# Row-maximum pass of the attention jobs: two heads share the PE array by row halves, with new key and query placement and SBUF bookkeeping

A Trainium2 kernel in Tile, reviewed for correctness before it was run.

## The reference

~~~python
import math
import jax
import jax.numpy as jnp
from jax import lax
import numpy as np
D_MODEL = 1024
BATCH = 1
SEQ = 128
DEPTH = 2
DEC_BATCH = 1
DEC_SEQ = 512
PAST_LEN = 128
GRID_W = 64
N_EVEN = (DEPTH + 1) // 2
N_ODD = DEPTH // 2
HEAD_DIM = 64
H_A = 8
QK_NOPE = 64
QK_ROPE = 32
V_A = 64
Q_LORA = 256
KV_LORA = 128
H_B = 4
DH_B = HEAD_DIM
H_C = 8
KV_C = 2
DH_C = HEAD_DIM
H_D = 8
DH_D = HEAD_DIM
NA_WIN_ROWS = 8
NA_WIN_COLS = 16
MIX_EVEN = H_A * V_A + H_B * 2 * DH_B
MIX_ODD = H_C * DH_C + H_D * DH_D
EVEN_SIZES = (Q_LORA, KV_LORA, QK_ROPE, H_B * 2 * DH_B, H_B * 2 * DH_B, H_B * 2 * DH_B)
ODD_SIZES = (H_C * DH_C, KV_C * DH_C, KV_C * DH_C, H_D * DH_D, H_D * DH_D, H_D * DH_D)
D_FF = 2816
CONV_WIDTH = 3
Q_BLOCK = 128
ROPE_THETA = 10000.0
EPS = 1e-6
NEG_INF = -1e30
kernel_name = "hybrid_mla_diff_gqa_natten_dit_step"
def rmsnorm(x, w):
    xf = x.astype(jnp.float32)
    y = xf * lax.rsqrt(jnp.mean(xf * xf, axis=-1, keepdims=True) + EPS)
    return (y * w.astype(jnp.float32)).astype(x.dtype)
def split_cols(z, sizes):
    return jnp.split(z, np.cumsum(sizes)[:-1].tolist(), axis=-1)
def adaln(cvec, w, b):
    m = jax.nn.silu(cvec) @ w + b
    return jnp.split(m, 6, axis=-1)
def modulate(x, shift, scale):
    return x * (1.0 + scale[:, None, :]) + shift[:, None, :]
def axial_rope_table(n_tokens, rot_dim):
    t = np.arange(n_tokens)
    n_freq = rot_dim // 4
    inv = 1.0 / (ROPE_THETA ** (np.arange(n_freq) / n_freq))
    ang = np.concatenate([(t // GRID_W)[:, None] * inv[None, :],
                          (t % GRID_W)[:, None] * inv[None, :]], axis=-1)
    return jnp.asarray(np.cos(ang), jnp.float32), jnp.asarray(np.sin(ang), jnp.float32)
def apply_rope(x, cos, sin):
    shape = (cos.shape[0],) + (1,) * (x.ndim - 3) + (cos.shape[1],)
    cos = cos.reshape(shape).astype(x.dtype)
    sin = sin.reshape(shape).astype(x.dtype)
    half = x.shape[-1] // 2
    x1, x2 = x[..., :half], x[..., half:]
    return jnp.concatenate([x1 * cos - x2 * sin, x1 * sin + x2 * cos], axis=-1)
def map_query_blocks(fn, q):
    b, s = q.shape[0], q.shape[1]
    nb = s // Q_BLOCK
    qb = jnp.moveaxis(q.reshape((b, nb, Q_BLOCK) + q.shape[2:]), 1, 0)
    out = jnp.moveaxis(lax.map(fn, qb), 0, 1)
    return out.reshape((b, s) + out.shape[3:])
def mla_attend(q, k_nope, k_pe, v):
    scale = (QK_NOPE + QK_ROPE) ** -0.5
    def block(qb):
        s = (jnp.einsum('bqhd,bthd->bhqt', qb[..., :QK_NOPE], k_nope)
             + jnp.einsum('bqhr,btr->bhqt', qb[..., QK_NOPE:], k_pe)).astype(jnp.float32) * scale
        p = jax.nn.softmax(s, axis=-1).astype(v.dtype)
        return jnp.einsum('bhqt,bthd->bqhd', p, v)
    return map_query_blocks(block, q)
def diff_attend(q, k, v, lam):
    scale = q.shape[-1] ** -0.5
    def block(qb):
        s = jnp.einsum('bqhcd,bthcd->bhcqt', qb, k).astype(jnp.float32) * scale
        p = jax.nn.softmax(s, axis=-1)
        a = (p[:, :, 0] - lam * p[:, :, 1]).astype(v.dtype)
        return jnp.einsum('bhqt,bthd->bqhd', a, v)
    return map_query_blocks(block, q)
def gqa_attend(q, k, v):
    scale = q.shape[-1] ** -0.5
    def block(qb):
        s = jnp.einsum('bqkgd,btkd->bkgqt', qb, k).astype(jnp.float32) * scale
        p = jax.nn.softmax(s, axis=-1).astype(v.dtype)
        return jnp.einsum('bkgqt,btkd->bqkgd', p, v)
    return map_query_blocks(block, q)
def neighbourhood_attend(q, k, v, k_ctx, v_ctx, rpb):
    b, s, h, dh = q.shape
    rows = s // GRID_W
    kr = min(NA_WIN_ROWS, rows)
    kc = NA_WIN_COLS
    r = np.arange(rows)
    rs = np.clip(r - kr // 2, 0, rows - kr)
    band = rs[:, None] + np.arange(kr)[None, :]
    col = np.arange(GRID_W)
    cs = np.clip(col - kc // 2, 0, GRID_W - kc)
    col_ok = (col[None, :] >= cs[:, None]) & (col[None, :] < cs[:, None] + kc)
    dr = band - r[:, None] + NA_WIN_ROWS - 1
    dc = np.clip(col[None, :] - col[:, None] + kc - 1, 0, 2 * kc - 2)
    bias = rpb[:, dr[:, None, :, None], dc[None, :, None, :]].astype(jnp.float32)
    scale = dh ** -0.5
    qg = q.reshape(b, rows, GRID_W, h, dh)
    kg = k.reshape(b, rows, GRID_W, h, dh)[:, band]
    vg = v.reshape(b, rows, GRID_W, h, dh)[:, band]
    s_loc = jnp.einsum('brqhd,brkwhd->bhrqkw', qg, kg).astype(jnp.float32) * scale + bias[None]
    s_loc = jnp.where(col_ok[None, None, None, :, None, :], s_loc, NEG_INF)
    s_ctx = jnp.einsum('brqhd,bthd->bhrqt', qg, k_ctx).astype(jnp.float32) * scale
    n_loc = kr * GRID_W
    sc = jnp.concatenate([s_loc.reshape(b, h, rows, GRID_W, n_loc), s_ctx], axis=-1)
    p = jax.nn.softmax(sc, axis=-1).astype(v.dtype)
    p_loc = p[..., :n_loc].reshape(b, h, rows, GRID_W, kr, GRID_W)
    p_ctx = p[..., n_loc:]
    out = (jnp.einsum('bhrqkw,brkwhd->brqhd', p_loc, vg)
           + jnp.einsum('bhrqt,bthd->brqhd', p_ctx, v_ctx))
    return out.reshape(b, s, h, dh)
def even_mixer(u, w_in, w_out, w_uq, q_norm_w, kv_norm_w, w_uk, w_uv, diff_lam, diff_subln_w,
               lam_init, ctx=None, rope=None):
    b, s, _ = u.shape
    cq, ckv, kpe, qd, kd, vd = split_cols(u @ w_in, EVEN_SIZES)
    q = (rmsnorm(cq, q_norm_w) @ w_uq).reshape(b, s, H_A, QK_NOPE + QK_ROPE)
    ckv = rmsnorm(ckv, kv_norm_w)
    qd = qd.reshape(b, s, H_B, 2, DH_B)
    kd = kd.reshape(b, s, H_B, 2 * DH_B)
    vd = vd.reshape(b, s, H_B, 2 * DH_B)
    state = (ckv, kpe, kd, vd)
    if ctx is None:
        ckv_all, kpe_all, kd_all, vd_all = state
    else:
        cos_a, sin_a, cos_h, sin_h = rope
        q = jnp.concatenate([q[..., :QK_NOPE], apply_rope(q[..., QK_NOPE:], cos_a, sin_a)], axis=-1)
        qd = apply_rope(qd, cos_h, sin_h)
        kd_rot = apply_rope(kd.reshape(b, s, H_B, 2, DH_B), cos_h, sin_h).reshape(b, s, H_B, 2 * DH_B)
        ckv_all = jnp.concatenate([ckv, ctx[0]], axis=1)
        kpe_all = jnp.concatenate([apply_rope(kpe, cos_a, sin_a), ctx[1]], axis=1)
        kd_all = jnp.concatenate([kd_rot, ctx[2]], axis=1)
        vd_all = jnp.concatenate([vd, ctx[3]], axis=1)
    t = ckv_all.shape[1]
    k_nope = (ckv_all @ w_uk).reshape(b, t, H_A, QK_NOPE)
    v_a = (ckv_all @ w_uv).reshape(b, t, H_A, V_A)
    o_a = mla_attend(q, k_nope, kpe_all, v_a)
    lf = diff_lam.astype(jnp.float32)
    lam = jnp.exp(jnp.sum(lf[0] * lf[1])) - jnp.exp(jnp.sum(lf[2] * lf[3])) + lam_init
    o_b = diff_attend(qd, kd_all.reshape(b, t, H_B, 2, DH_B), vd_all, lam)
    o_b = rmsnorm(o_b, diff_subln_w) * (1.0 - lam_init)
    o = jnp.concatenate([o_a.reshape(b, s, H_A * V_A), o_b.reshape(b, s, H_B * 2 * DH_B)], axis=-1)
    return o @ w_out, state
def odd_mixer(u, w_in, w_out, qk_norm_w, rpb, ctx=None, rope=None):
    b, s, _ = u.shape
    qc, kc, vc, qn, kn, vn = split_cols(u @ w_in, ODD_SIZES)
    qc = rmsnorm(qc.reshape(b, s, H_C, DH_C), qk_norm_w[0])
    kc = rmsnorm(kc.reshape(b, s, KV_C, DH_C), qk_norm_w[1])
    vc = vc.reshape(b, s, KV_C, DH_C)
    qn = qn.reshape(b, s, H_D, DH_D)
    kn = kn.reshape(b, s, H_D, DH_D)
    vn = vn.reshape(b, s, H_D, DH_D)
    state = (kc, vc, kn, vn)
    if ctx is None:
        o_c = gqa_attend(qc.reshape(b, s, KV_C, H_C // KV_C, DH_C), kc, vc)
        o_d = gqa_attend(qn[:, :, :, None], kn, vn)[:, :, :, 0]
    else:
        cos_h, sin_h = rope
        qc = apply_rope(qc, cos_h, sin_h)
        k_all = jnp.concatenate([apply_rope(kc, cos_h, sin_h), ctx[0]], axis=1)
        v_all = jnp.concatenate([vc, ctx[1]], axis=1)
        o_c = gqa_attend(qc.reshape(b, s, KV_C, H_C // KV_C, DH_C), k_all, v_all)
        o_d = neighbourhood_attend(qn, kn, vn, ctx[2], ctx[3], rpb)
    o = jnp.concatenate([o_c.reshape(b, s, H_C * DH_C), o_d.reshape(b, s, H_D * DH_D)], axis=-1)
    return o @ w_out, state
def conv_ffn(u, w_up, conv_w, conv_b, w_down):
    z = u @ w_up
    zp = jnp.pad(z, ((0, 0), (1, 1), (0, 0)))
    z = zp[:, :-2] * conv_w[0] + zp[:, 1:-1] * conv_w[1] + zp[:, 2:] * conv_w[2] + conv_b
    gate, val = jnp.split(z, 2, axis=-1)
    return (jax.nn.silu(gate) * val) @ w_down
def setup_inputs(seed: int = 0) -> dict:
    key = jax.random.key(seed)
    ks = iter(jax.random.split(key, 40))
    def nrm(shape, scale=1.0):
        return jax.random.normal(next(ks), shape, jnp.float32) * scale
    def gain(shape):
        return 1.0 + nrm(shape, 0.05)
    return {
        "x_prompt": nrm((BATCH, SEQ, D_MODEL)),
        "x_sample": nrm((DEC_BATCH, DEC_SEQ, D_MODEL)),
        "c": nrm((DEC_BATCH, D_MODEL)),
        "cache_mla_ckv": nrm((DEC_BATCH, N_EVEN, PAST_LEN, KV_LORA)),
        "cache_mla_kpe": nrm((DEC_BATCH, N_EVEN, PAST_LEN, QK_ROPE)),
        "cache_diff_k": nrm((DEC_BATCH, N_EVEN, PAST_LEN, H_B, 2 * DH_B)),
        "cache_diff_v": nrm((DEC_BATCH, N_EVEN, PAST_LEN, H_B, 2 * DH_B)),
        "cache_gqa_k": nrm((DEC_BATCH, N_ODD, PAST_LEN, KV_C, DH_C)),
        "cache_gqa_v": nrm((DEC_BATCH, N_ODD, PAST_LEN, KV_C, DH_C)),
        "cache_na_k": nrm((DEC_BATCH, N_ODD, PAST_LEN, H_D, DH_D)),
        "cache_na_v": nrm((DEC_BATCH, N_ODD, PAST_LEN, H_D, DH_D)),
        "c_ctx": nrm((D_MODEL,)),
        "norm_w": gain((DEPTH, 4, D_MODEL)),
        "w_mod": nrm((DEPTH, D_MODEL, 6 * D_MODEL), 0.5 * D_MODEL ** -0.5),
        "b_mod": nrm((DEPTH, 6 * D_MODEL), 0.01),
        "w_in_even": nrm((N_EVEN, D_MODEL, sum(EVEN_SIZES)), D_MODEL ** -0.5),
        "w_out_even": nrm((N_EVEN, MIX_EVEN, D_MODEL), MIX_EVEN ** -0.5),
        "w_uq": nrm((N_EVEN, Q_LORA, H_A * (QK_NOPE + QK_ROPE)), Q_LORA ** -0.5),
        "q_norm_w": gain((N_EVEN, Q_LORA)),
        "kv_norm_w": gain((N_EVEN, KV_LORA)),
        "w_uk": nrm((N_EVEN, KV_LORA, H_A * QK_NOPE), KV_LORA ** -0.5),
        "w_uv": nrm((N_EVEN, KV_LORA, H_A * V_A), KV_LORA ** -0.5),
        "diff_lam": nrm((N_EVEN, 4, DH_B), 0.1),
        "diff_subln_w": gain((N_EVEN, 2 * DH_B)),
        "w_in_odd": nrm((N_ODD, D_MODEL, sum(ODD_SIZES)), D_MODEL ** -0.5),
        "w_out_odd": nrm((N_ODD, MIX_ODD, D_MODEL), MIX_ODD ** -0.5),
        "qk_norm_w": gain((N_ODD, 2, DH_C)),
        "na_rpb": nrm((N_ODD, H_D, 2 * NA_WIN_ROWS - 1, 2 * NA_WIN_COLS - 1), 0.1),
        "w_up": nrm((DEPTH, D_MODEL, 2 * D_FF), D_MODEL ** -0.5),
        "conv_w": nrm((DEPTH, CONV_WIDTH, 2 * D_FF), CONV_WIDTH ** -0.5),
        "conv_b": nrm((DEPTH, 2 * D_FF), 0.01),
        "w_down": nrm((DEPTH, D_FF, D_MODEL), D_FF ** -0.5),
    }
def reference(x_prompt, x_sample, c, cache_mla_ckv, cache_mla_kpe, cache_diff_k, cache_diff_v,
              cache_gqa_k, cache_gqa_v, cache_na_k, cache_na_v, c_ctx, norm_w, w_mod, b_mod,
              w_in_even, w_out_even, w_uq, q_norm_w, kv_norm_w, w_uk, w_uv, diff_lam, diff_subln_w,
              w_in_odd, w_out_odd, qk_norm_w, na_rpb, w_up, conv_w, conv_b, w_down):
    n_lat = x_sample.shape[1]
    cos_a, sin_a = axial_rope_table(n_lat, QK_ROPE)
    cos_h, sin_h = axial_rope_table(n_lat, HEAD_DIM)
    hp, hs = x_prompt, x_sample
    even_states, odd_states = [], []
    for l in range(DEPTH):
        mp = adaln(c_ctx[None, :], w_mod[l], b_mod[l])
        ms = adaln(c, w_mod[l], b_mod[l])
        up = modulate(rmsnorm(hp, norm_w[l, 0]), mp[0], mp[1])
        us = modulate(rmsnorm(hs, norm_w[l, 0]), ms[0], ms[1])
        i = l // 2
        if l % 2 == 0:
            lam_init = 0.8 - 0.6 * math.exp(-0.3 * l)
            args = (w_in_even[i], w_out_even[i], w_uq[i], q_norm_w[i], kv_norm_w[i], w_uk[i],
                    w_uv[i], diff_lam[i], diff_subln_w[i], lam_init)
            yp, st = even_mixer(up, *args)
            ys, _ = even_mixer(us, *args,
                               ctx=(cache_mla_ckv[:, i], cache_mla_kpe[:, i], cache_diff_k[:, i], cache_diff_v[:, i]),
                               rope=(cos_a, sin_a, cos_h, sin_h))
            even_states.append(st)
        else:
            args = (w_in_odd[i], w_out_odd[i], qk_norm_w[i], na_rpb[i])
            yp, st = odd_mixer(up, *args)
            ys, _ = odd_mixer(us, *args,
                              ctx=(cache_gqa_k[:, i], cache_gqa_v[:, i], cache_na_k[:, i], cache_na_v[:, i]),
                              rope=(cos_h, sin_h))
            odd_states.append(st)
        hp = hp + mp[2][:, None, :] * rmsnorm(yp, norm_w[l, 1])
        hs = hs + ms[2][:, None, :] * rmsnorm(ys, norm_w[l, 1])
        up = modulate(rmsnorm(hp, norm_w[l, 2]), mp[3], mp[4])
        us = modulate(rmsnorm(hs, norm_w[l, 2]), ms[3], ms[4])
        hp = hp + mp[5][:, None, :] * rmsnorm(conv_ffn(up, w_up[l], conv_w[l], conv_b[l], w_down[l]), norm_w[l, 3])
        hs = hs + ms[5][:, None, :] * rmsnorm(conv_ffn(us, w_up[l], conv_w[l], conv_b[l], w_down[l]), norm_w[l, 3])
    new_mla_ckv = jnp.stack([st[0] for st in even_states], axis=1)
    new_mla_kpe = jnp.stack([st[1] for st in even_states], axis=1)
    new_diff_k = jnp.stack([st[2] for st in even_states], axis=1)
    new_diff_v = jnp.stack([st[3] for st in even_states], axis=1)
    new_gqa_k = jnp.stack([st[0] for st in odd_states], axis=1)
    new_gqa_v = jnp.stack([st[1] for st in odd_states], axis=1)
    new_na_k = jnp.stack([st[2] for st in odd_states], axis=1)
    new_na_v = jnp.stack([st[3] for st in odd_states], axis=1)
    return (hp, hs, new_mla_ckv, new_mla_kpe, new_diff_k, new_diff_v, new_gqa_k, new_gqa_v, new_na_k, new_na_v)
_drawn_inputs = setup_inputs
def setup_inputs(seed=0):
    import zlib
    import numpy as np
    out = dict(_drawn_inputs(seed))
    spreads = {}
    factors = {'cache_mla_ckv': 4.397,
     'cache_mla_kpe': 8.0,
     'cache_gqa_k': 3.558,
     'cache_gqa_v': 2.902,
     'q_norm_w': 8.0,
     'diff_lam': 8.0,
     'diff_subln_w': 11.008,
     'na_rpb': 29.2,
     'conv_b': 8.0,
     'cache_na_k': 5.747,
     'cache_na_v': 4.845}
    for name, (base, spread) in spreads.items():
        noise = np.random.default_rng([zlib.crc32(name.encode()), seed]).standard_normal(out[name].shape)
        drawn = base * np.exp(spread * noise) if base else spread * noise
        out[name] = jnp.asarray(drawn.astype(out[name].dtype))
    for name, factor in factors.items():
        out[name] = (out[name] * factor).astype(out[name].dtype)
    return out
~~~

## The kernel before

This version passed the check below.

Parts that the change does not touch are left out, as marked.

~~~python
import math
from contextlib import ExitStack
import numpy as np
import concourse.bass as bass
import concourse.tile as tile
from concourse import mybir
from concourse._compat import with_exitstack
F32 = mybir.dt.float32
F32R = mybir.dt.float32r
AF = mybir.ActivationFunctionType
ALU = mybir.AluOpType
AX = mybir.AxisListType
PSUM = bass.MemoryType.PSUM
AFTER = mybir.DependencyInfo(mybir.DependencyClass.Sync, mybir.DependencyReason.DATA)
DM = 1024
NCTX = 128
NLAT = 512
NT = NCTX + NLAT
HALF = NT // 2
ROWS = 8
COLS = 64
NFF = 22
EPS = 1e-6
NEG = -1e30
LAM_INIT = 0.8 - 0.6 * math.exp(-0.3 * 0)
PARTS = [5, 6, 6, 5]
POOL_ADDS = ()
POOL_LO = ()
AHEAD = 1000
NRAW = 5
HFMM = True
WMB = 4
ORD = (1, 5)
EORD = (1, 5)
AH = 1
_SM, _NM, _NS = ("sm", 4), ("nm", 3), ("ns", 4)
_ALL = {"sm": _SM, "po": _SM, "ad": _SM, "nm": _NM, "ns": _NS}
BANKS = {"start": _ALL, "att0": _ALL, "att1": _ALL, "ffn0": _ALL, "ffn1": _ALL}
LOWENG = False
PACE = (1, 0, 6)
CFG = {"att0": ('xxsv', 4, 1, True, 2), "att1": ('vsxx', 4, 0, True, 2)}
TAIL = {"att0": 7, "att1": 9}
CUTS = {"op": 352, "dl": 352, "end": 384}
NCST = 5204
FULL = {5: 2, 8: 3}
KEEP = {5: 2, 8: 0}
NA_RANGES = [(0, 192), (64, 320), (192, 448), (320, 512)]
NA_COMB = [0, 192, 192, 448]
NA_LOC = [0, 192, 448, 704]
@with_exitstack
def tile_step(ctx: ExitStack, tc: tile.TileContext, a: dict):
    nc = tc.nc
    PE, ACT, DVE, POOL, SP = nc.tensor, nc.scalar, nc.vector, nc.gpsimd, nc.sync
    cp = ctx.enter_context(tc.tile_pool(name="cp", bufs=1))
    rp = ctx.enter_context(tc.tile_pool(name="rp", bufs=27))
    dp = ctx.enter_context(tc.tile_pool(name="dp", bufs=1, space=bass.MemoryType.DRAM))
    pp = ctx.enter_context(tc.tile_pool(name="pp", bufs=1, space=PSUM))
    pq = ctx.enter_context(tc.tile_pool(name="pq", bufs=4, space=PSUM))
    def dr(name, dt=F32):
        return dw(name, dt)[:, 0:1280]
    def dw(name, dt=F32):
        return rp.tile([128, 1284], dt, tag="dr", name=name)
    def d2(t):
        return t.rearrange("p (a b) -> p a b", a=2)
    def pmm(name):
        return pp.tile([128, 1024], F32, tag="mm", name=name, bufs=2)
    banks = dict(BANKS["start"])
    def psm(name, kind="sm"):
        tag, bufs = banks[kind]
        return pq.tile([128, 512], F32, tag=tag, name=name, bufs=bufs)
    def pnm(name):
        return psm(name, "nm")
    cst = cp.tile([128, NCST], F32, name="cst")
# ... lines 74 to 82 left out
    rings = {}
    def ring(tag, cols, bufs, dt=F32):
        if tag not in rings:
            rings[tag] = [0, [place([128, cols]) for _ in range(bufs)]]
        r = rings[tag]
# ... lines 88 to 90 left out
    def wt(tag, name, dt=F32):
        if tag in ("k4", "rope32"):
            return dr(name, dt)[:, 0:1024]
        return rp.tile([128, 1024], dt, tag=tag, name=name, bufs={"wr": 2, "wm": WMB}.get(tag, 3))
    def bf(t):
        return t.bitcast(F32)
    def const(name, shape, src):
# ... lines 98 to 100 left out
    SPILL, SWAP, PLACE, OUT = POOL, ACT, SP, ACT
    SPN, SPG = SP, SP
# ... lines 103 to 113 left out
    DVE.memset(mhalf, -0.5)
    def load_w(src, n, name, kept=False, low=None):
        raw = wt("wr", f"wr_{name}")
        SP.dma_start(raw[:, :n], src)
# ... lines 118 to 139 left out
    def pview(pt, m=128, cut=HALF):
        return pt[:m, 512 - cut : 512 - cut + NT]
    def proj(pt, ws, xs, m=128, e=0, first=True, last=True):
        n = len(ws)
        o = [t[:, 0:HALF] for t in pt] if isinstance(pt, list) else halves(pt, m, e)
# ... lines 145 to 225 left out
    class Squares:
# ... lines 227 to 235 left out
        def flush(self):
            for m, s, c, last in self.due:
                for k in range(m - 3, m + 1):
                    for p in s.add(self.slot(k)[:, c]):
                        tc.add_manual_dep(p.ins, last.ins.name, AFTER)
# ... lines 241 to 248 left out
    def adaln_steps(l, b, wide=False):
        st = {}
        def load():
            for r in range(2):
                nm = f"wm{l}{b}{r}"
                st[r] = rp.tile([128, 1284], F32, tag="ww", name=nm, bufs=16)[:, 0:1024] if wide else wt("wm", nm)
                SP.dma_start(st[r], a["wmod"][l, b, r])
        def prod():
            st["pt"] = psm(f"ada{l}{b}", "ad")
            for r in range(2):
                for j in range(4):
                    PE.matmul(st["pt"][32 * j : 32 * j + 32, 0:256], silu_c[:, 4 * r + j, :], st[r][:, j * 256 : (j + 1) * 256], start=(r == 0), stop=(r == 1))
        def fin():
            e = sq_tile(f"e{l}{b}").rearrange("p a b -> p (a b)")[:, 0:256]
            ACT.activation(e, st["pt"][:, 0:256], AF.Copy)
# ... lines 264 to 284 left out
    def square_h(h, y, hf, cut, name):
        c = hcols(hf, cut)
        sums = Sums(c.stop - c.start, 8, name)
        for g in range(2):
            for i in range(4 * g, 4 * g + 4):
                last = ACT.activation(d2(y[i // 2])[:, i % 2, c], d2(h[i // 2])[:, i % 2, c], AF.Square)
            for i in range(4 * g, 4 * g + 4):
                for p in sums.add(d2(y[i // 2])[:, i % 2, c]):
                    tc.add_manual_dep(p.ins, last.ins.name, AFTER)
# ... lines 294 to 323 left out
    class Raw:
# ... lines 325 to 332 left out
        def half(self, h, hf, A):
            for c, (hi, lo) in enumerate(self.pairs):
                x = d2(h[c // 2])[:, c % 2, :]
                for s, e, ty in regions(self.cut)[hf]:
                    sc = A[:, c, ty : ty + 1]
# ... lines 338 to 342 left out
        def take(self, pt, dst, cut):
            zb = ring("zb", 2, 4)
            DVE.tensor_copy(zb, pt[:, 510 - cut : 512 - cut])
            DVE.tensor_tensor(dst, pview(pt, cut=cut), self.r, op=ALU.mult)
# ... lines 347 to 349 left out
    for i in range(4):
        SP.dma_start(d2(h[i]), a["xT"][:, 2 * i : 2 * i + 2, :])
    sums = Sums(NT, 8, "x")
    for c in range(8):
        sq = sq_tile(f"sqx{c}").rearrange("p a b -> p (a b)")
        ACT.activation(sq, d2(h[c // 2])[:, c % 2, :], AF.Square)
        sums.add(sq)
    first = [wslices(load_w(a["w_e"][j], 1024, n), 8) for j, n in enumerate(("cq0", "cq1", "ckv"))]
    r = sums.rstd(DM)
    for i in range(4):
        DVE.tensor_tensor(d2(h[i]), d2(h[i]), r.unsqueeze(1).to_broadcast([128, 2, NT]), op=ALU.mult)
    u = new_pairs("u0")
    pts = [pmm("pcq0"), pmm("pcq1"), [psm(f"pckv{hf}", "ns") for hf in range(2)]]
    def ada_pair(q):
        steps = [adaln_steps(0, b, wide=True) for b in (q, 4 + q)]
        for fs in zip(*steps):
            for f in fs:
# ... lines 367 to 386 left out
    sel2 = cp.tile([128, 260], F32R, name="sel2")
# ... lines 388 to 390 left out
    lamin = stage[:, 260:516].rearrange("p (i d) -> p i d", i=4)
    SP.dma_start(stage[:, 260:516], a["dlam"].to_broadcast([128, 256]))
    swl = place([128, 1])
    DVE.tensor_scalar(swl, subw, 1.0 - LAM_INIT, None, op0=ALU.mult)
    lams = place([128, 2])
    nlam = place([128, 1])
    def lam_column():
        DVE.tensor_tensor(lamin[:, 0:2, :], lamin[:, 0:4:2, :], lamin[:, 1:4:2, :], op=ALU.mult)
        DVE.reduce_sum(lams, lamin[:, 0:2, :], axis=AX.X)
        ACT.activation(lams, lams, AF.Exp)
        DVE.tensor_tensor(nlam, lams[:, 1:2], lams[:, 0:1], op=ALU.subtract)
        DVE.tensor_scalar(nlam, nlam, -LAM_INIT, None, op0=ALU.add)
    def table(name, parts):
        t = dr(name)
        out, c = [], 0
        for p in parts:
            n = a[p].shape[1]
            SP.dma_start(t[:, c : c + n], a[p])
            out.append(t[:, c : c + n])
            c += n
        return out
    def scratch(name, shape):
        return dp.tile(shape, F32, name=name)
    def max_steps(pr):
        mx = ring("mx", 8, 2)
        def one(m, qt):
            mp = pr.maps[m]
            pt = pmm(f"pm{pr.name}{m}{qt}")
            ql = mp.qmax[:, qt * 128 : (qt + 1) * 128]
            col = mx[:, m * 4 + qt : m * 4 + qt + 1]
            for hf in range(2):
                PE.matmul(pt[:, hf * 512 : hf * 512 + 320], ql, mp.kmax[:, hf * 320 : hf * 320 + 320], start=True, stop=True)
            DVE.reduce_max(col, d2(pt)[:, :, 0:320], axis=AX.XY)
        def near(m, qts):
            mp = pr.maps[m]
            pt = pmm(f"pm{pr.name}{m}{qts[0]}")
            for i, qt in enumerate(qts):
                s, e = NA_RANGES[qt]
                n = e - s
                ql = mp.qmax[:, qt * 128 : (qt + 1) * 128]
                o = pt[:, 512 * i : 512 * i + 128 + n]
                PE.matmul(o[:, 0:128], ql, mp.kmax[:, 512:640], start=True, stop=True)
                PE.matmul(o[:, 128:], ql, mp.kmax[:, s:e], start=True, stop=False)
                PE.matmul(o[:, 128:], mp.ident, mp.combS[:, NA_COMB[qt] : NA_COMB[qt] + n], start=False, stop=True)
            c0, step = m * 4 + qts[0], qts[1] - qts[0]
            DVE.reduce_max(mx[:, c0 : c0 + step + 1 : step], d2(pt)[:, :, 0 : 128 + n], axis=AX.X)
        def fin():
            pm = psm(f"pmx{pr.name}")
            PE.matmul(pm[0:8, 0:128], mx, ident, start=True, stop=True)
            mr = pr.att.mr[pr.idx % 2][0:8].bitcast(F32R)
            ACT.activation(mr, pm[0:8, 0:128], AF.Copy, scale=-1.0)
            for m, mp in enumerate(pr.maps):
                PLACE.dma_start(bf(mp.maxrow), bf(mr[4 * m : 4 * m + 4, :]))
        if pr.na:
            return [lambda m=m, q=q: near(m, q) for m in range(2) for q in ((0, 3), (1, 2))], fin
        return [lambda m=m, qt=qt: one(m, qt) for m in range(2) for qt in range(4)], fin
    def score_steps(pr):
        def setup():
            pr.kt4 = wt("k4", f"ps{pr.name}")
            if not pr.na:
                accs = wt("wr" if pr.idx % 2 == 0 else "wm", f"ac{pr.name}")
            for m, mp in enumerate(pr.maps):
                mp.p = {}
                mp.acc = None if pr.na else accs[:, 512 * m : 512 * m + 512]
        def passes(out, mp, keys, q, last=True):
            n = len(mp.passes)
            for i, (kap, qap) in enumerate(mp.passes):
                PE.matmul(out, kap[:, keys], qap[:, q], start=(i == 0), stop=(last and i == n - 1))
        full = slice(0, 512)
        def dense(m, g):
            mp = pr.maps[m]
            nk = 2 if g < 2 else 1
            pt = pmm(f"st{pr.name}{m}{g}")
            for kk in range(nk):
                kt = 2 * g + kk
                passes(pt[:, kk * 512 : kk * 512 + 512], mp, slice(kt * 128, kt * 128 + 128), full)
            pd = wt(("wh", "wl")[g], f"p{pr.name}{m}{g}") if g < 2 else pr.kt4[:, m * 512 : m * 512 + 512]
            ACT.activation(pd, pt[:, 0 : nk * 512], AF.Exp, scale=pr.scale)
            for kk in range(nk):
                mp.p[2 * g + kk] = (pd[:, kk * 512 : kk * 512 + 512], 0, 512)
            if g == 0:
                POOL.tensor_tensor(mp.acc, pd[:, 0:512], pd[:, 512:1024], op=ALU.add)
            else:
                for kk in range(nk):
                    POOL.tensor_tensor(mp.acc, mp.acc, pd[:, kk * 512 : kk * 512 + 512], op=ALU.add)
        def na_ctx(m):
            mp = pr.maps[m]
            pc = psm(f"sc{pr.name}{m}")
            passes(pc, mp, slice(512, 640), full)
            pctx = pr.kt4[:, m * 512 : m * 512 + 512]
            ACT.activation(pctx, pc, AF.Exp, scale=pr.scale)
            mp.p[4] = (pctx, 0, 512)
        def na_loc(m):
            mp = pr.maps[m]
            loc = wt(("wh", "wl")[m], f"pl{pr.name}{m}")
            pt = pmm(f"sl{pr.name}{m}")
            for j in range(4):
                s, e = NA_RANGES[j]
                o = (0, 192, 512, 768)[j]
                out, n, c0 = pt[:, o : o + e - s], e - s, NA_COMB[j]
                passes(out, mp, slice(j * 128, j * 128 + 128), slice(s, e), False)
                PE.matmul(out, mp.ident, mp.combT[:, c0 : c0 + n], start=False, stop=False)
                w0 = 64 if j == 0 else 0
                PE.matmul(out, mp.ident, mp.lowT[:, w0 : w0 + n], start=False, stop=True)
            ACT.activation(loc[:, 0:896].rearrange("p (b n) -> p b n", b=2), d2(pt)[:, :, 0:448], AF.Exp, scale=pr.scale)
            for j in range(4):
                s, e = NA_RANGES[j]
                mp.p[j] = (loc[:, NA_LOC[j] : NA_LOC[j] + e - s], s, e)
        if pr.na:
            steps = [lambda m=m, f=f: f(m) for m in range(2) for f in (na_ctx, na_loc)]
        else:
            steps = [lambda m=m, g=g: dense(m, g) for m in range(2) for g in range(3)]
        first = steps[0]
        steps[0] = lambda: (setup(), first())
        return steps
    KT_ORDER = [4, 0, 1, 2, 3]
    group = {}
    def value_steps(pr):
        def one(i):
            kt = KT_ORDER[i]
            if i == 0:
                pr.po = [psm(f"po{pr.name}{m}", "po") for m in range(2 if pr.diff else 1)]
                if pr.na and pr.idx % 2 == 0:
                    group["ps"] = psm(f"su{pr.name}")
            for m, mp in enumerate(pr.maps):
                pj, s, e = mp.p[kt]
                out = pr.po[m] if pr.diff else pr.po[0][64 * m : 64 * m + 64]
                PE.matmul(out[:, s:e], mp.v(kt), pj, start=(i == 0), stop=(i == 4))
            if pr.na:
                pr.ps = group["ps"]
                for m, mp in enumerate(pr.maps):
                    pj, s, e = mp.p[kt]
                    row = 64 * (pr.idx % 2) + 32 * m
                    PE.matmul(group["ps"][row : row + 32, s:e], ones, pj, start=(i == 0), stop=(i == 4))
        def fin():
            ACT.activation(pr.of[:, 128:640], pr.po[0], AF.Copy)
            if pr.diff:
# ... lines 528 to 575 left out
    def prompt_steps(pr):
# ... lines 577 to 602 left out
        def values():
# ... lines 604 to 606 left out
            else:
                for m, mp in enumerate(pr.maps):
                    PE.matmul(po[64 * m : 64 * m + 64, 0:128], mp.v(-1), st.et[:, m, :], start=True, stop=True)
            ACT.activation(pr.of[:, 0:128], po[:, 0:128], AF.Copy)
        return [scores_, transpose, values]
    def attention(name, jobs, fill, tail):
# ... lines 613 to 625 left out
        load(0)
        steps, fin = max_steps(prs[0])
        for f in steps:
            f()
            yield
        fin()
        load(1)
        lag = []
        for i in range(n + 2):
            if i + 2 < n:
                load(i + 2)
            mx, mfin = max_steps(prs[i + 1]) if i + 1 < n else ([], None)
            sc = score_steps(prs[i]) if i < n else []
            pv, vfin = value_steps(prs[i - 1]) if 1 <= i <= n else ([], None)
            pm = prompt_steps(prs[i]) if i < n else []
            if i >= 3 and i % 2 == 1:
                lag += norm_steps([prs[i - 3], prs[i - 2]])
            ns = len(sc)
            for s in range(6):
                scs = sc[s * ns // 6 : (s + 1) * ns // 6]
                mxs = mx[min(s, span) * len(mx) // span : min(s + 1, span) * len(mx) // span]
                if early and fill:
                    fill.pop(0)()
                if i >= TAIL[name] and tail:
                    tail.pop(0)()
                for kind in step:
                    if kind == "v":
                        if s < len(pv):
                            pv[s]()
                        if s == 5 and vfin:
                            vfin()
                    elif kind == "s":
                        for f in scs:
                            f()
                    elif kind == "x":
                        if mxs:
                            mxs.pop(0)()
                if s == span and mfin:
                    mfin()
                if s % 2 == odd and pm:
                    pm[s // 2]()
                if lag and (i < n or s >= 1):
                    lag.pop(0)()
                if not early and fill:
                    fill.pop(0)()
        for f in lag + tail:
            f()
    class Slots:
        def __init__(self, name, rows):
            self.name, self.rows = name, rows
            self.a = []
            self.n = 0
        def next(self, second=True):
            i = self.n % 6
            self.n += 1
            if i == len(self.a):
                self.a.append([dr(f"{self.name}1{i}", F32R), None])
            if second and self.a[i][1] is None:
                t2 = self.a[i][1] = dr(f"{self.name}2{i}", F32R)
                for r in self.rows:
                    DVE.memset(bf(t2[r : r + 1, 512:1152]), 1.0)
            return self.a[i]
    def place64(slots, H, Lo, m):
        a1, a2 = slots.next()
        rs = slice(64 * m, 64 * m + 64)
        PLACE.dma_start(bf(a1[0:64, 0:1152]), H[rs, 0:1152])
        PLACE.dma_start(bf(a1[64:128, 0:512]), H[rs, 0:512])
        PLACE.dma_start(bf(a1[64:128, 512:1152]), Lo[rs, 512:1152])
        PLACE.dma_start(bf(a2[0:64, 0:512]), Lo[rs, 0:512])
        PLACE.dma_start(bf(a2[0:64, 512:1152]), H[rs, 512:1152])
        mp = Obj()
        mp.maxrow = a2[64:65, 0:512].rearrange("p (t q) -> p t q", t=4)
        mp.qmax, mp.kmax = a1[:, 0:512], a1[:, 512:1152]
        mp.passes = [(a1[:, 512:1152], a1[:, 0:512]), (a2[0:65, 512:1152], a2[0:65, 0:512])]
        return mp
    def new_pair(name, na, diff, dim, of):
        pr = Obj()
        pr.name, pr.na, pr.diff, pr.scale, pr.of = name, na, diff, dim ** -0.5, of
        pr.maps, pr.after = [], None
        return pr
    def vslot(v, t6):
        return v[t6 // 2][:, (t6 % 2) * 640 : (t6 % 2) * 640 + 640]
    def vkt(v, kt):
        return vslot(v, {-1: 0, 4: 5}.get(kt, kt + 1))
    def v_proj(key, u, name):
        v = [dr(f"{name}{i}") for i in range(3)]
        pts = [pmm(f"p{name}0"), pmm(f"p{name}1"), psm(f"p{name}2")]
        ps = [pts[t // 2][:, (t % 2) * 512 : (t % 2) * 512 + 512] for t in range(5)]
        for kk in range(4):
            hi, lo = load_w(a[key][kk], 1024, f"{name}w{kk}")
            for k2 in range(2):
                k = 2 * kk + k2
                w0, w1 = hi[:, k2 * 512 : k2 * 512 + 512], lo[:, k2 * 512 : k2 * 512 + 512]
                uh, ul = u[k]
                for t in range(5):
                    c = slice(t * 128, t * 128 + 128)
                    PE.matmul(ps[t], uh[:, c], w0, start=(k == 0), stop=False)
                    PE.matmul(ps[t], uh[:, c], w1, start=False, stop=False)
# ... lines 724 to 730 left out
    def spill(dst, t, n, queue=SPILL):
        queue.dma_start(dst[:, 0:n], bf(t[:, 0:n]))
    def copy_to(dst, raw=None):
        return lambda pt, cut=HALF: raw.take(pt, dst, cut) if raw else ACT.activation(dst, pview(pt), AF.Copy)
    def rope(x, xs, c, s, blk):
        n = x.shape[1]
# ... lines 737 to 744 left out
    def mixer_even(u, o, fill, tail, pts):
# ... lines 746 to 753 left out
        for j in range(4):
# ... lines 755 to 758 left out
            def evac_k(pt, j=j, t=t):
                x = t["t"]
                ACT.activation(x[:, 640:1280], pview(pt), AF.Copy)
                OUT.dma_start(a["o_dk"][j], x[:, 640:768])
                POOL.tensor_copy(dctx[:, 256 * j : 256 * j + 256].rearrange("p (a b) -> p a b", a=2), d2(x)[:, :, 0:128])
                xs = dr(f"dxs{j}")
                turn = rope(d2(x)[:, :, 128:640], xs[:, 0:1024].rearrange("p (a b) -> p a b", a=2), c64, s64, 32)
                SP.dma_start(xs[:, 1024:1152], a["c_dk"][j])
                def finish():
# ... lines 768 to 770 left out
                    spill(dL[j], xs, 1152)
                late.append(finish)
            dchunks.append([(a["w_e"][3 + j], f"eq{j}", evac_q), (a["w_e"][7 + j], f"ek{j}", evac_k)])
        cq = dr("cq")
        ckv = dr("ckv")
# ... lines 776 to 779 left out
        ws = wslices(load_w(a["w_kpe"], 256, "kpe"), 8, 32)
        pt = pmm("pkpe")
        proj(pt, ws, u, 32)
        ACT.activation(kp[0:32, 0:640], pview(pt, 32), AF.Copy)
# ... lines 784 to 839 left out
        def up_proj(j):
# ... lines 841 to 854 left out
            spill(mH[j], H, 1152)
            spill(mL[j], Lo, 1152)
        qr, qs = dr("qr"), dr("qrs")
        for j in range(2):
            cc = slice(512 + j * 128, 640 + j * 128)
            pt = pmm(f"pqr{j}")
            proj(pt, [(w[0][:, cc], w[1][:, cc]) for w in wq], qhl)
            ACT.activation(qr[:, j * 640 : j * 640 + 640], pview(pt), AF.Copy)
            POOL.tensor_copy(mctx[:, 1024 + j * 128 : 1152 + j * 128], qr[:, j * 640 : j * 640 + 128])
        qs2 = qs[:, 0:1024].rearrange("p (a b) -> p a b", a=2)
        turn = rope(d2(qr)[:, :, 128:640], qs2, c32, s32, 16)
        chunks(dchunks[2][1:], u, False)
        up_proj(0)
# ... lines 868 to 878 left out
        for t6 in range(6):
            ps = psm(f"pvm{t6}")
            c = slice(t6 * 128, t6 * 128 + 128)
            PE.matmul(ps, kh[:, c], wv[0][:, 0:512], start=True, stop=False)
            PE.matmul(ps, kh[:, c], wv[1][:, 0:512], start=False, stop=False)
            PE.matmul(ps, kl[:, c], wv[0][:, 0:512], start=False, stop=True)
            ACT.activation(vslot(vm, t6)[:, 0:512], ps, AF.Copy)
        lam_column()
# ... lines 887 to 890 left out
        def subln_steps(j):
# ... lines 892 to 898 left out
            def scale():
                x = o[4 + j]
                r = st["s"].rstd(128)
                DVE.tensor_tensor(x, x, r, op=ALU.mult)
                DVE.tensor_scalar(x, x, swl, None, op0=ALU.mult)
            return [square, scale]
        def diff_job(j):
            def load():
                pr = new_pair(f"D{j}", False, True, 64, o[4 + j])
                for m in range(2):
                    mp = place64(slots, dH[j], dL[j], m)
                    rs = slice(64 * m, 64 * m + 64)
                    mp.ctx = [(dctx[rs, 256 * j : 256 * j + 128], dctx[rs, 256 * j + 128 : 256 * j + 256])]
                    mp.v = lambda kt: vkt(vd, kt)[:, j * 128 : j * 128 + 128]
                    pr.maps.append(mp)
                pr.after = subln_steps(j)
                return pr
            return load
        def mla_job(j):
            def load():
                pr = new_pair(f"M{j}", False, False, 96, o[j])
                for m in range(2):
                    hd = 2 * j + m
                    a1, a2 = slots.next()
                    rs = slice(64 * m, 64 * m + 64)
                    rr = slice(32 * (hd % 4), 32 * (hd % 4) + 32)
                    qc = (hd // 4) * 512
                    PLACE.dma_start(bf(a1[0:64, 0:1152]), mH[j][rs, 0:1152])
                    PLACE.dma_start(bf(a2[0:64, 0:1152]), mL[j][rs, 0:1152])
                    PLACE.dma_start(bf(a1[64:96, 0:512]), rH[rr, qc : qc + 512])
                    PLACE.dma_start(bf(a2[64:96, 0:512]), rL[rr, qc : qc + 512])
                    PLACE.dma_start(bf(a1[64:96, 512:1152]), kHL[:, 0:640])
                    PLACE.dma_start(bf(a2[64:96, 512:1152]), kHL[:, 640:1280])
                    DVE.memset(bf(a1[96:97, 512:1152]), 1.0)
                    mp = Obj()
                    mp.maxrow = a2[96:97, 0:512].rearrange("p (t q) -> p t q", t=4)
                    mp.qmax, mp.kmax = a1[0:96, 0:512], a1[0:96, 512:1152]
                    mp.passes = [(a1[0:96, 512:1152], a1[0:96, 0:512]), (a2[0:96, 512:1152], a1[0:96, 0:512]), (a1[0:97, 512:1152], a2[0:97, 0:512])]
                    mp.ctx = [
                        (mctx[rs, j * 128 : j * 128 + 128], mctx[rs, 512 + j * 128 : 640 + j * 128]),
                        (mctx[rr, 1024 + (hd // 4) * 128 : 1152 + (hd // 4) * 128], kpc[rr, 0:128]),
                    ]
                    mp.v = lambda kt, hd=hd: vkt(vm, kt)[:, hd * 64 : hd * 64 + 64]
                    pr.maps.append(mp)
                return pr
            return load
        att = attention("att0", [diff_job(j) for j in range(4)] + [mla_job(j) for j in range(4)], fill, tail)
        for i in range(8):
            next(att)
            if i in EORD:
                chunks([dchunks[3][i == EORD[1]]], u, False)
        late.pop(0)()
        for _ in att:
            pass
    def mixer_odd(raw, o, fill, tail, first, h):
        c64, s64 = table("rope64", ("c64", "s64"))
        bst, bexr = dr("bst"), dr("bexr", F32R)
        SP.dma_start(bst[:, 0:640], a["bexp"])
        ACT.activation(bexr[:, 0:640], bst[:, 0:640], AF.Copy)
        nH = [scratch(f"nH{j}", [128, 1152]) for j in range(4)]
        nL = [scratch(f"nL{j}", [128, 1152]) for j in range(4)]
        gQ = [scratch(f"gQ{j}", [128, 1024]) for j in range(4)]
        gK = scratch("gK", [128, 1280])
        kv = dr("kcvc")
        qc = [dr(f"qc{i}") for i in range(2)]
        qv = [d2(qc[j // 2])[:, j % 2, :] for j in range(4)]
        dsts = [(0, "qc0", qv[0]), (4, "kc", kv[:, 0:640]), (1, "qc1", qv[1]), (2, "qc2", qv[2]), (3, "qc3", qv[3]), (5, "vc", kv[:, 640:1280])]
        items = [(a["w_oi"][j], n, copy_to(d, raw if i < NRAW else None)) for i, (j, n, d) in enumerate(dsts)]
        chunks(items[:NRAW], raw, first)
        u = new_pairs("u1")
        modulate(h, raw.r, u, mA[1][0], modv[1][:, 0:8, :], "a1")
        chunks(items[NRAW:], u, False)
        gctx, nctx = dr("gctx"), dr("nctx")
        kctx = ring("kctx", 256, 1)
        items = []
        for j in range(4):
# ... lines 975 to 978 left out
            def evac_k(pt, j=j, t=t):
                x = t["t"]
                ACT.activation(x[:, 640:1280], pview(pt), AF.Copy)
                OUT.dma_start(a["o_nk"][j], x[:, 640:768])
                ACT.activation(nctx[:, 256 * j : 256 * j + 256].rearrange("p (a b) -> p a b", a=2), d2(x)[:, :, 0:128], AF.Copy)
                ck = ring("nck", 128, 1)
                SP.dma_start(ck, a["c_nk"][j])
                H, Lo = dr(f"nh{j}", F32R), dr(f"nl{j}", F32R)
                two = lambda z: z[:, 0:1024].rearrange("p (a b) -> p a b", a=2)
                split(d2(x)[:, :, 128:640], two(H), two(Lo))
                split(ck, H[:, 1024:1152], Lo[:, 1024:1152])
                spill(nH[j], H, 1152, SPN)
                spill(nL[j], Lo, 1152, SPN)
            items += [(a["w_oi"][6 + j], f"nq{j}", evac_q), (a["w_oi"][10 + j], f"nk{j}", evac_k)]
        ht = [pnm(f"hn{hf}") for hf in range(2)]
        for j, x in enumerate([*qv, kv[:, 0:640]]):
            sq = sq_tile(f"hs{j}").rearrange("p a b -> p (a b)")
            ACT.activation(sq, x, AF.Square)
            r0 = 32 * (j % 4)
            for hf in range(2):
                lhs = bsel[:, 32:64] if j == 4 else bsel[:, 0:32]
                PE.matmul(ht[hf][r0 : r0 + 32, 0:HALF], lhs, sq[:, hcols(hf)], start=(j < 4), stop=(j not in (0,)))
        r, hl = dr("hr"), dr("hx", F32R)
        for hf in range(2):
# ... lines 1003 to 1014 left out
        def key_heads():
# ... lines 1016 to 1024 left out
            def finish():
                turn()
                split_in(kr, ks, 640)
                spill(gK, ks, 1280, SPG)
            return finish
        def query_heads(j):
            x = qv[j]
            headnorm(x, j, qknw[:, 0:1])
            POOL.tensor_copy(gctx[:, 128 * j : 128 * j + 128], x[:, 0:128])
            xs = dr(f"gxs{j}")
            xr = xs[:, 512:1024]
            turn = rope(x[:, 128:640].unsqueeze(1), xr.unsqueeze(1), c64, s64, 32)
            def finish():
                turn()
                split_in(xr, xs, 512)
                spill(gQ[j], xs, 1024, SPG)
            return finish
        slots = Slots("q1", (64,))
        kk, masks, lows = [], [], []
        def gqa_job(j):
            def load():
                if j == 0:
                    for g in range(2):
                        rs = slice(64 * g, 64 * g + 64)
                        t = dr(f"gk{g}", F32R)
                        PLACE.dma_start(bf(t[0:64, 0:640]), gK[rs, 0:640])
                        PLACE.dma_start(bf(t[64:128, 0:640]), gK[rs, 640:1280])
                        PLACE.dma_start(bf(t[0:64, 640:1280]), gK[rs, 0:640])
                        DVE.memset(bf(t[64:65, 640:1280]), 1.0)
                        kk.append(t)
                pr = new_pair(f"G{j}", False, False, 64, o[j])
                g = j // 2
                for m in range(2):
                    rs = slice(64 * m, 64 * m + 64)
                    t, _ = slots.next(False)
                    PLACE.dma_start(bf(t[0:64, 0:1024]), gQ[j][rs, :])
                    PLACE.dma_start(bf(t[64:128, 0:512]), gQ[j][rs, 0:512])
                    mp = Obj()
                    mp.maxrow = t[64:65, 512:1024].rearrange("p (t q) -> p t q", t=4)
                    mp.qmax, mp.kmax = t[:, 0:512], kk[g][:, 0:640]
                    mp.passes = [(kk[g][:, 0:640], t[:, 0:512]), (kk[g][0:65, 640:1280], t[0:65, 512:1024])]
                    mp.ctx = [(gctx[rs, 128 * j : 128 * j + 128], kctx[rs, 128 * g : 128 * g + 128])]
                    mp.v = lambda kt: vkt(vn, kt)[:, 512 + 64 * g : 576 + 64 * g]
                    pr.maps.append(mp)
                return pr
            return load
        chunks(items[2:3], u, False)
        late = key_heads()
        for j in range(4):
            if j < 3:
                chunks(items[3 + j : 4 + j], u, False)
            if j == 3:
                pre = gqa_job(0)()
            now = query_heads(j)
            late()
            late = now
        vn = v_proj("w_ov", u, "vn")
        late()
        SP.dma_start(vslot(vn, 5)[:, 0:512], a["c_nv"])
        SP.dma_start(vslot(vn, 5)[:, 512:640], a["c_gv"])
        OUT.dma_start(a["o_nv"], vslot(vn, 0)[:, 0:512])
        for t in range(5):
            ps = psm(f"vct{t}")
            PE.transpose(ps[:, 0:128], kv[:, 640 + t * 128 : 768 + t * 128], ident)
            ACT.activation(vslot(vn, t)[:, 512:640], ps[:, 0:128], AF.Copy)
        OUT.dma_start(a["o_gv"], vslot(vn, 0)[:, 512:640])
        def na_job(j):
            def load():
                if j == 0:
                    masks.extend(table("masks", ("maskT", "maskS")))
                if j % 2 == 0:
                    lows.append(dr(f"cl{j}", F32R))
                    ACT.activation(lows[-1][:, 1024:1152], ident, AF.Copy)
                pr = new_pair(f"N{j}", True, False, 64, o[4 + j])
                for m in range(2):
                    mp = place64(slots, nH[j], nL[j], m)
                    hd = 2 * j + m
                    rs = slice(64 * m, 64 * m + 64)
                    mp.ctx = [(nctx[rs, 256 * j : 256 * j + 128], nctx[rs, 256 * j + 128 : 256 * j + 256])]
                    mp.v = lambda kt, hd=hd: vkt(vn, kt)[:, hd * 64 : hd * 64 + 64]
                    comb = dr(f"cb{hd}", F32R)
                    low = lows[hd // 4]
                    mp.ident = low[:, 1024:1152]
                    mp.lowT = low[:, 256 * (hd % 4) : 256 * (hd % 4) + 256]
                    SP.dma_start(bf(mp.lowT), bias["L"][hd].rearrange("c r n -> (c r) n"))
                    for nm, mask, b0 in (("T", masks[0], 0), ("S", masks[1], 640)):
                        tb = ring("tb", 256, 2)
                        SP.dma_start(tb, bias[nm][hd].rearrange("c r n -> (c r) n"))
                        cb = comb[:, b0 : b0 + 640]
                        for s0, n, m0 in ((64, 192, 0), (0, 256, 192), (0, 192, 448)):
                            POOL.tensor_tensor(cb[:, m0 : m0 + n], tb[:, s0 : s0 + n], mask[:, m0 : m0 + n], op=ALU.add)
                        setattr(mp, "comb" + nm, cb)
                    pr.maps.append(mp)
                return pr
            return load
        att = attention("att1", [lambda: pre] + [gqa_job(j) for j in range(1, 4)] + [na_job(j) for j in range(4)], fill, tail)
        for i in range(8):
            next(att)
# ... lines 1123 to 1126 left out
    def conv(z, l, c, acc):
# ... lines 1128 to 1130 left out
        L = NCTX
# ... lines 1132 to 1234 left out
    def bias_tables():
        for nm in ("T", "S"):
# ... lines 1237 to 1242 left out
            for nm2, part in (("T", hi), ("L", lo)) if nm == "T" else (("S", hi),):
# ... lines 1244 to 1246 left out
                t = dp.tile([8, 16, 8, 256], F32, name=f"bias{nm2}")
# ... lines 1248 to 1328 left out
def _rope(rot):
# ... lines 1330 to 1335 left out
    return np.tile(np.concatenate([c, c], 0), (rep, 1)), np.tile(np.concatenate([-s, s], 0), (rep, 1))
# ... lines 1337 to 1424 left out
_OUTS = {
# ... lines 1426 to 1443 left out
def kernel(**inputs):
# ... lines 1445 to 1449 left out
    for name, x in arrays.items():
        args[name] = nc.dram_tensor(f"in_{name}", x.shape, mybir.dt.from_np(x.dtype), kind="ExternalInput").ap()
    for name, shape in _OUTS.items():
        args[name] = nc.dram_tensor(f"out_{name}", shape, F32, kind="ExternalOutput").ap()
# ... lines 1454 to 1458 left out
~~~

## The change

The softmax stabiliser only needs an approximate row maximum, so the differential and GQA jobs now compute it from the high parts of q and k alone. That product contracts over 64 rows. Map 0 sits on partitions 0 to 63 and map 1 on 64 to 127, so the two matmuls of a step occupy different row halves of the array and write different PSUM banks. Each step covers one query tile and half of the keys for both maps, and a final elementwise maximum joins the two key halves. MLA and neighbourhood jobs keep their own maximum passes.

~~~diff
--- before.py
+++ after.py
@@ -40,9 +40,9 @@
 PACE = (1, 0, 6)
 CFG = {"att0": ('xxsv', 4, 1, True, 2), "att1": ('vsxx', 4, 0, True, 2)}
 TAIL = {"att0": 7, "att1": 9}
 CUTS = {"op": 352, "dl": 352, "end": 384}
-NCST = 5204
+NCST = 5236
 FULL = {5: 2, 8: 3}
 KEEP = {5: 2, 8: 0}
 NA_RANGES = [(0, 192), (64, 320), (192, 448), (320, 512)]
 NA_COMB = [0, 192, 192, 448]
@@ -411,17 +411,23 @@
         return out
     def scratch(name, shape):
         return dp.tile(shape, F32, name=name)
     def max_steps(pr):
-        mx = ring("mx", 8, 2)
+        mx, mh = ring("mx", 8, 2), ring("mh", 16, 2)
         def one(m, qt):
             mp = pr.maps[m]
             pt = pmm(f"pm{pr.name}{m}{qt}")
             ql = mp.qmax[:, qt * 128 : (qt + 1) * 128]
             col = mx[:, m * 4 + qt : m * 4 + qt + 1]
             for hf in range(2):
                 PE.matmul(pt[:, hf * 512 : hf * 512 + 320], ql, mp.kmax[:, hf * 320 : hf * 320 + 320], start=True, stop=True)
             DVE.reduce_max(col, d2(pt)[:, :, 0:320], axis=AX.XY)
+        def both(qt, hf):
+            pt = pmm(f"pm{pr.name}{qt}{hf}")
+            for m, mp in enumerate(pr.maps):
+                q, k = mp.hh
+                PE.matmul(pt[:, m * 512 : m * 512 + 320], q[:, qt * 128 : (qt + 1) * 128], k[:, hf * 320 : hf * 320 + 320], start=True, stop=True)
+            DVE.reduce_max(mh[:, 8 * hf + qt : 8 * hf + qt + 5 : 4], d2(pt)[:, :, 0:320], axis=AX.X)
         def near(m, qts):
             mp = pr.maps[m]
             pt = pmm(f"pm{pr.name}{m}{qts[0]}")
             for i, qt in enumerate(qts):
@@ -434,16 +440,20 @@
                 PE.matmul(o[:, 128:], mp.ident, mp.combS[:, NA_COMB[qt] : NA_COMB[qt] + n], start=False, stop=True)
             c0, step = m * 4 + qts[0], qts[1] - qts[0]
             DVE.reduce_max(mx[:, c0 : c0 + step + 1 : step], d2(pt)[:, :, 0 : 128 + n], axis=AX.X)
         def fin():
+            if pr.maps[0].hh and not pr.na:
+                DVE.tensor_tensor(mx, mh[:, 0:8], mh[:, 8:16], op=ALU.max)
             pm = psm(f"pmx{pr.name}")
             PE.matmul(pm[0:8, 0:128], mx, ident, start=True, stop=True)
             mr = pr.att.mr[pr.idx % 2][0:8].bitcast(F32R)
             ACT.activation(mr, pm[0:8, 0:128], AF.Copy, scale=-1.0)
             for m, mp in enumerate(pr.maps):
                 PLACE.dma_start(bf(mp.maxrow), bf(mr[4 * m : 4 * m + 4, :]))
         if pr.na:
             return [lambda m=m, q=q: near(m, q) for m in range(2) for q in ((0, 3), (1, 2))], fin
+        if pr.maps[0].hh:
+            return [lambda qt=qt, hf=hf: both(qt, hf) for qt in range(4) for hf in range(2)], fin
         return [lambda m=m, qt=qt: one(m, qt) for m in range(2) for qt in range(4)], fin
     def score_steps(pr):
         def setup():
             pr.kt4 = wt("k4", f"ps{pr.name}")
@@ -687,16 +697,18 @@
             return self.a[i]
     def place64(slots, H, Lo, m):
         a1, a2 = slots.next()
         rs = slice(64 * m, 64 * m + 64)
-        PLACE.dma_start(bf(a1[0:64, 0:1152]), H[rs, 0:1152])
-        PLACE.dma_start(bf(a1[64:128, 0:512]), H[rs, 0:512])
-        PLACE.dma_start(bf(a1[64:128, 512:1152]), Lo[rs, 512:1152])
+        other = slice(64 - 64 * m, 128 - 64 * m)
+        PLACE.dma_start(bf(a1[rs, 0:1152]), H[rs, 0:1152])
+        PLACE.dma_start(bf(a1[other, 0:512]), H[rs, 0:512])
+        PLACE.dma_start(bf(a1[other, 512:1152]), Lo[rs, 512:1152])
         PLACE.dma_start(bf(a2[0:64, 0:512]), Lo[rs, 0:512])
         PLACE.dma_start(bf(a2[0:64, 512:1152]), H[rs, 512:1152])
         mp = Obj()
         mp.maxrow = a2[64:65, 0:512].rearrange("p (t q) -> p t q", t=4)
         mp.qmax, mp.kmax = a1[:, 0:512], a1[:, 512:1152]
+        mp.hh = (a1[rs, 0:512], a1[rs, 512:1152])
         mp.passes = [(a1[:, 512:1152], a1[:, 0:512]), (a2[0:65, 512:1152], a2[0:65, 0:512])]
         return mp
     def new_pair(name, na, diff, dim, of):
         pr = Obj()
@@ -932,8 +944,9 @@
                     DVE.memset(bf(a1[96:97, 512:1152]), 1.0)
                     mp = Obj()
                     mp.maxrow = a2[96:97, 0:512].rearrange("p (t q) -> p t q", t=4)
                     mp.qmax, mp.kmax = a1[0:96, 0:512], a1[0:96, 512:1152]
+                    mp.hh = None
                     mp.passes = [(a1[0:96, 512:1152], a1[0:96, 0:512]), (a2[0:96, 512:1152], a1[0:96, 0:512]), (a1[0:97, 512:1152], a2[0:97, 0:512])]
                     mp.ctx = [
                         (mctx[rs, j * 128 : j * 128 + 128], mctx[rs, 512 + j * 128 : 640 + j * 128]),
                         (mctx[rr, 1024 + (hd // 4) * 128 : 1152 + (hd // 4) * 128], kpc[rr, 0:128]),
@@ -1051,8 +1064,12 @@
                         PLACE.dma_start(bf(t[64:128, 0:640]), gK[rs, 640:1280])
                         PLACE.dma_start(bf(t[0:64, 640:1280]), gK[rs, 0:640])
                         DVE.memset(bf(t[64:65, 640:1280]), 1.0)
                         kk.append(t)
+                    t = dr("gk2", F32R)
+                    for g in range(2):
+                        PLACE.dma_start(bf(t[64:128, 640 * g : 640 * g + 640]), gK[64 * g : 64 * g + 64, 0:640])
+                    kk.append(t)
                 pr = new_pair(f"G{j}", False, False, 64, o[j])
                 g = j // 2
                 for m in range(2):
                     rs = slice(64 * m, 64 * m + 64)
@@ -1061,8 +1078,9 @@
                     PLACE.dma_start(bf(t[64:128, 0:512]), gQ[j][rs, 0:512])
                     mp = Obj()
                     mp.maxrow = t[64:65, 512:1024].rearrange("p (t q) -> p t q", t=4)
                     mp.qmax, mp.kmax = t[:, 0:512], kk[g][:, 0:640]
+                    mp.hh = (t[rs, 0:512], kk[2][rs, 640 * g : 640 * g + 640] if m else kk[g][rs, 0:640])
                     mp.passes = [(kk[g][:, 0:640], t[:, 0:512]), (kk[g][0:65, 640:1280], t[0:65, 512:1024])]
                     mp.ctx = [(gctx[rs, 128 * j : 128 * j + 128], kctx[rs, 128 * g : 128 * g + 128])]
                     mp.v = lambda kt: vkt(vn, kt)[:, 512 + 64 * g : 576 + 64 * g]
                     pr.maps.append(mp)
~~~

## The check

The check is the build for the chip, then a run in the instruction-level simulator with its race detector on. The run must end, and the outputs must be finite and agree with the reference within bounds. The ways it can end:

A. it passes
B. a data race: two accesses to the same memory (SBUF, PSUM or DRAM) that nothing orders, a PSUM bank conflict among them
C. a semaphore race: a wait that different increments can meet, or an increment or clear that is not ordered with a wait and can change what the wait sees
D. deadlock or hang: instructions wait on each other for ever, whether the build finds the cycle, the simulator stops, or the run times out
E. NaN or inf turns up in an output or on the way
F. wrong values: finite, but they differ from the reference by more than the check allows
G. a read of memory that was never written or still holds another tile's data, or an access out of bounds
H. the build refuses the kernel: no space, an operand or instruction that the hardware rules do not allow, or a check of the builder such as low-precision accumulation
I. the chip stops the program with an error

## The review, before the run

**Layout in `place64`.** For m=0, `rs` is 0:64 and `other` is 64:128, as before. For m=1 the halves swap: `a1[rs, 0:1152]` holds high q and high k, and `a1[other, ...]` holds high q and low k.
- The first score pass contracts all 128 rows, so swapping the halves only changes summation order.
- The second pass uses `a2`, which is unchanged, with its ones row and `maxrow` still at row 64.
- `near` contracts all of `a1`, so the NA jobs are unaffected.
- MLA jobs that reuse a slot rewrite every row they read.

**GQA operands.** `t[0:64, 0:512]` and `t[64:128, 0:512]` both hold high q. For m=0 the key is `kk[g][0:64, 0:640]`, which is high. Rows 64:128 of `kk[g]` are low, so m=1 needs `kk[2]`.
- `kk[2]` is filled from `gK[64 * g : 64 * g + 64, 0:640]` for both g, so columns 0:1280 of rows 64:128 are written. Rows 0:63 are never read.
- The conditional binds only to the second tuple element.
- `kk[2]` is appended after the g loop, so its index is right.
- The `gK` spill comes from `key_heads().finish`, called at j=0. `pre` is built at j=3, so Tile sees the DRAM write first.

**Index arithmetic.** `both` puts map m in bank m of `pt`. The reduce gives [128,2], written to `mh` columns 8·hf+qt and 8·hf+qt+4. The largest slice end is 8+3+5=16, within the ring's 16 columns. Thus `mh` is 8·hf+4·m+qt, and the `ALU.max` of the two halves yields `mx[4*m+qt]`, the order `fin` expects. All 640 keys are covered by 2×320.

**Control flow.** The new list has 8 steps, as the old one did, so the eight `next(att)` calls still line up and `fin` still follows every reduce. `hh` is set in all three constructors. NA is excluded in both tests.

**PSUM.** Each matmul is a complete start/stop group in its own bank. The two row tiles write different banks, which the Trainium skill's PSUM page requires for concurrent row tiles. The reduce reads only the 320 written columns per bank. `pmm` use is unchanged at one tile per step.

**Reuse and ordering.** `mh` is a two-deep ring inside `cst`, taken once per job like `mx`. Tile orders its DVE writers and readers, and the `mx` write against the PE read.

**Slots of tag `dr` (27).** `gk2` adds one tile, live from `pre` until G3's maximum pass (i=2).
- At `query_heads(3)` the visible live set is u 8, `kv` 1, `qc` 1, `gxs` 2, contexts 2, `hx` 1, `bexr` 1, rope 1, `kk` 3 and t 2, or 22.
- At the late projections inside the first eight steps: u 8, x/nh/nl 3, `kk` 3, t 2, vn 3 and contexts 2, or 21.
- At i=2: a1 6, a2 2, combos 2, mask 1, low 1, vn 3, contexts 2, `kk` 2 and `k4` 2, or 21.
- The apparent peak comes at i=4, when N2 is loaded and N0 is scored: 12 slots, 6 combos, 2 lows, 1 mask, 3 vn, 1 context and 2 `k4`, or 27. By then `gk2` is dead.

Hidden lines could hold more tiles, but the visible counts while `gk2` is live leave room.

**Space.** `mh` needs 2×16=32 columns, and `NCST` grows by exactly 32. That is 128 bytes per partition; free space cannot be read from the excerpt.

**Numerics.** The maximum now omits q_hi·k_lo. The same approximate maximum enters every exponent of a row and cancels on normalisation. Only overflow matters, or underflow of the row's sum, and the omitted term is far below the fp32 exponent range.

**Least trust.** First is the F32R matmul with operands starting at partition 64. The visible prompt operands `mp.ctx` already start at partition 64, but in F32. The output here starts at partition 0 with all 128 columns, so the column group is full. Next is SBUF room and slots around `gk2`.

A 78%, B 2%, C 1%, D 6%, E 1%, F 4%, G 2%, H 5%, I 1%.

Forecast: A

## The result

The version passed the check. It also gave the right result on a Trainium2 chip.

## Which parts matter

Each of these was run through the same check:

- the change without its part at lines 691 to 693 (from `PLACE.dma_start(bf(a1[0:64, 0:1152]), H[rs, 0:1152])`) of the kernel before: passed the check

## Why

The change holds because operands, output banks and result columns stay paired through every step. Part of the new work also feeds a quantity that the softmax cancels.

**Operands.** `mp.hh = (a1[rs, 0:512], a1[rs, 512:1152])` takes q and k from the same 64 partitions. For m=1, the `rs` and `other` lines put high q and high k on rows 64 to 127, and high q and low k on rows 0 to 63. The first score pass and `near` contract all 128 rows, so the swapped halves give the same sum of products. The three a1 transfers cover every row of columns 0 to 1151, so nothing unwritten is read. For GQA, `kk[2]` receives both key groups on rows 64 to 127, and only those rows are read.

**The part left out.** With the old three transfers but the new `mp.hh`, map 1 of a differential job reads rows 64 to 127, where k is the low part. Its "maximum" is then taken over q_hi·k_lo, near zero instead of near the row's largest score. That version also passed.

The reason lies in how the value is used. `fin` writes the negated maximum through `mp.maxrow`. The second score pass adds it to every key of the row, multiplied by a row of ones. The exponentials in `pd` feed both the value product and `mp.acc`, so a common factor cancels in the normalisation, whose lines are left out. Apart from rounding, only overflow or underflow could show. The drawn `cache_diff_k` has no enlarging factor, and the scores are multiplied by 1/8, so the unshifted exponents should stay modest; that is an estimate.

So the swap makes the stabiliser accurate, and the check does not need it for these inputs. A pass therefore cannot confirm that `kk[2]` holds the right keys or the `mh` columns the right maxima, since a finite wrong shift could cancel in the same way. Those rest on reading.

**Columns.** `mh[:, 8 * hf + qt : 8 * hf + qt + 5 : 4]` selects two columns, qt and qt+4, in the half chosen by `hf`. Over four query tiles and two halves all 16 columns are written. `ALU.max` of `mh[:, 0:8]` and `mh[:, 8:16]` yields the order that `fin` transposes. A stop of `+ 4` would select one column against two reduced values (not run).

**Guard.** `place64` also sets `hh` for NA jobs, so `and not pr.na` in `fin` matters. Without it, `fin` would overwrite the maxima of `near` with an earlier job's `mh` contents; the effect is not run.

**PSUM and schedule.** Map m writes `pt[:, m * 512 : m * 512 + 320]`, its own bank, in one matmul with `start=True, stop=True`. One shared bank for two row tiles is the form the Trainium skill's PSUM page reports as an error or wrong sums on the chip (not run). The list keeps eight steps, and two per outer step with a span of 4 finish before `mfin` at `s == span`. The reduce, the maximum and the PE read go through tracked tiles, so Tile orders them.

**Space.** `ring("mh", 16, 2)` needs 32 columns, exactly the growth of `NCST`. The added `dr` tile `gk2` fits, since the build and run ended. How much room remains is not shown.

## On a chip

The reported Trainium2 run gave the right result, so it covers the two row-half matmuls as issued. Whether the simulator would report two row tiles colliding in one PSUM bank is not shown; the code gives them separate banks, and the Trainium skill's PSUM page names a shared bank as the hazard. That run no more pins the exact maxima than the check does.

## The review in hindsight

The forecast was right. The steps that bear on it most were the index count ("Thus `mh` is 8·hf+4·m+qt"), the separate banks, and the numerics line: "The same approximate maximum enters every exponent of a row and cancels on normalisation. Only overflow matters".

That last line was not carried far enough. The review checked the swap in `place64` and wrote that "m=1 needs `kk[2]`", which is true of an accurate maximum. It did not ask what the check would see if a maximum were taken from low keys. The run with the old transfers shows that for map 1 of the differential jobs it still passes. By the review's own argument, wrong but finite keys in the stabiliser threaten the values mainly through overflow or underflow, and a pass is weaker evidence for the layout.

The slot count reached 27 of 27 at i=4 with lines left out; the build confirmed there was room, while the exact count stays unconfirmed.

## What to carry to other kernels

When a change touches only the shift subtracted before an exponential, ask separately whether the value is exact and whether it must be. A common shift cancels in the normalisation as long as no exponential overflows and the row's sum does not underflow, which depends on the inputs, so a passing check may say little about the data feeding it; here a run with one map's maxima taken from the low keys also passed. For matmuls split by row halves, check that both operands share the partitions, that the row tiles write different PSUM banks or quadrants unless a wait or an explicit drain orders them, and that any other reader of the rearranged tile is indifferent to the row order.
